# Retiming of slot-scheduled norm turns, sum-root finishes and softmax exponential/gate batches across ACT, DVE and PE

A Trainium2 kernel in raw Bass, reviewed for correctness before it was run.

## The reference

~~~python
import jax, jax.numpy as jnp
from jax import lax
import numpy as np
D_MODEL = 1024
BATCH = 1
SEQ = 1024
DEPTH = 1
DEC_BATCH = 1
DEC_SEQ = 32
PAST_LEN = 1024
CHUNK = 64
D_MIX = D_MODEL
D_RET = D_MIX // 2
H_RET = 4
DK_RET = D_RET // H_RET
DV_RET = DK_RET
D_CONV = D_MIX - D_RET
CONV_W = 3
D_IN = 4 * D_RET + 3 * D_CONV
ROPE_THETA = 10000.0
RMS_EPS = 1e-6
PEER_HEADS = 8
N_KEYS = 128
N_EXPERTS = N_KEYS * N_KEYS
PEER_TOPK = 16
D_KEY = 256
D_KEY_HALF = D_KEY // 2
PEER_BLOCK = 256
kernel_name = "hybrid_retention_shortconv_peer_stream_step"
def rms_scale(x):
    xf = x.astype(jnp.float32)
    return xf * lax.rsqrt(jnp.mean(xf * xf, axis=-1, keepdims=True) + RMS_EPS)
def rmsnorm(x, g):
    return (rms_scale(x) * g.astype(jnp.float32)).astype(x.dtype)
def retention_log_decay():
    return np.log1p(-np.exp2(-5.0 - np.arange(H_RET))).astype(np.float32)
def rotary(x, pos):
    half = x.shape[-1] // 2
    inv = ROPE_THETA ** (-jnp.arange(half, dtype=jnp.float32) / half)
    ang = pos.astype(jnp.float32)[:, None] * inv[None, :]
    cos = jnp.cos(ang).astype(x.dtype)
    sin = jnp.sin(ang).astype(x.dtype)
    x1, x2 = x[..., :half], x[..., half:]
    return jnp.concatenate([x1 * cos - x2 * sin, x1 * sin + x2 * cos], axis=-1)
def retention_block(state, q, k, v):
    L = q.shape[2]
    lg = jnp.asarray(retention_log_decay())
    idx = jnp.arange(L, dtype=jnp.float32)
    dist = jnp.abs(idx[:, None] - idx[None, :])
    intra_decay = jnp.exp(lg[:, None, None] * dist).astype(q.dtype)
    q_decay = jnp.exp(lg[:, None] * (idx + 1.0)).astype(q.dtype)
    k_decay = jnp.exp(lg[:, None] * (L - 1.0 - idx)).astype(q.dtype)
    chunk_decay = jnp.exp(lg * L).astype(q.dtype)
    scores = jnp.einsum('bhid,bhjd->bhij', q, k) * intra_decay
    o = (jnp.einsum('bhij,bhje->bhie', scores, v)
         + jnp.einsum('bhid,bhde->bhie', q * q_decay[..., None], state))
    new_state = (chunk_decay[:, None, None] * state
                 + jnp.einsum('bhjd,bhje->bhde', k * k_decay[..., None], v))
    return o, new_state
def retention(state, q, k, v):
    B, H, L, _ = q.shape
    if L <= CHUNK:
        return retention_block(state, q, k, v)
    n = L // CHUNK
    def to_chunks(t):
        return jnp.moveaxis(t.reshape(B, H, n, CHUNK, t.shape[-1]), 2, 0)
    def step(s, qkv):
        o, s_new = retention_block(s, qkv[0], qkv[1], qkv[2])
        return s_new, o
    s_fin, o = lax.scan(step, state, (to_chunks(q), to_chunks(k), to_chunks(v)))
    o = jnp.moveaxis(o, 0, 2).reshape(B, H, L, v.shape[-1])
    return o, s_fin
def short_conv(buf, u, w):
    L = u.shape[1]
    ext = jnp.concatenate([buf.astype(u.dtype), u], axis=1)
    y = w[0] * ext[:, 0:L]
    for j in range(1, CONV_W):
        y = y + w[j] * ext[:, j:j + L]
    return y, ext[:, L:]
def peer(x, wq, keys1, keys2, u_tab, v_tab):
    shp = x.shape
    xt = x.reshape(-1, shp[-1])
    T = xt.shape[0]
    n_blk = -(-T // PEER_BLOCK)
    pad = n_blk * PEER_BLOCK - T
    xt = jnp.pad(xt, ((0, pad), (0, 0))).reshape(n_blk, PEER_BLOCK, shp[-1])
    def block(xb):
        q = (xb @ wq).reshape(PEER_BLOCK, PEER_HEADS, 2, D_KEY_HALF)
        s1 = jnp.einsum('thd,hnd->thn', q[:, :, 0], keys1)
        s2 = jnp.einsum('thd,hnd->thn', q[:, :, 1], keys2)
        v1, i1 = lax.top_k(s1, PEER_TOPK)
        v2, i2 = lax.top_k(s2, PEER_TOPK)
        cand = (v1[..., :, None] + v2[..., None, :]).reshape(PEER_BLOCK, PEER_HEADS, PEER_TOPK * PEER_TOPK)
        cidx = (i1[..., :, None] * N_KEYS + i2[..., None, :]).reshape(PEER_BLOCK, PEER_HEADS, PEER_TOPK * PEER_TOPK)
        top_s, sel = lax.top_k(cand, PEER_TOPK)
        eidx = jnp.take_along_axis(cidx, sel, axis=-1)
        gate = jax.nn.softmax(top_s.astype(jnp.float32), axis=-1).astype(xb.dtype)
        act = jax.nn.gelu(jnp.einsum('td,thkd->thk', xb, u_tab[eidx]))
        return jnp.einsum('thk,thkd->td', gate * act, v_tab[eidx])
    out = lax.map(block, xt)
    return out.reshape(-1, shp[-1])[:T].reshape(shp)
def layer(x, ret_state, conv_buf, pos0, g_mix, w_in, conv_w, w_out, g_ffn, wq, keys1, keys2, u_tab, v_tab):
    B, L, _ = x.shape
    h = rmsnorm(x, g_mix)
    proj = h @ w_in
    q, k, v, g, gb, gc, hc = jnp.split(
        proj, [D_RET, 2 * D_RET, 3 * D_RET, 4 * D_RET, 4 * D_RET + D_CONV, 4 * D_RET + 2 * D_CONV], axis=-1)
    def heads(t):
        return t.reshape(B, L, H_RET, -1).transpose(0, 2, 1, 3)
    pos = pos0 + jnp.arange(L, dtype=jnp.int32)
    q = rotary(heads(q), pos) * (DK_RET ** -0.5)
    k = rotary(heads(k), pos)
    o, ret_new = retention(ret_state, q, k, heads(v))
    o = rms_scale(o).astype(x.dtype)
    o = o.transpose(0, 2, 1, 3).reshape(B, L, D_RET) * jax.nn.silu(g)
    conv_y, conv_new = short_conv(conv_buf, gc * hc, conv_w)
    c = gb * conv_y
    x = x + jnp.concatenate([o, c], axis=-1) @ w_out
    x = x + peer(rmsnorm(x, g_ffn), wq, keys1, keys2, u_tab, v_tab)
    return x, ret_new, conv_new
def setup_inputs(seed: int = 0) -> dict:
    key = jax.random.key(seed)
    ks = jax.random.split(key, 16)
    nrm = jax.random.normal
    f32 = jnp.float32
    return {
        "x_prompt": nrm(ks[0], (BATCH, SEQ, D_MODEL), f32),
        "x_sample": nrm(ks[1], (DEC_BATCH, DEC_SEQ, D_MODEL), f32),
        "state_ret": nrm(ks[2], (DEPTH, DEC_BATCH, H_RET, DK_RET, DV_RET), f32),
        "state_conv": nrm(ks[3], (DEPTH, DEC_BATCH, CONV_W - 1, D_CONV), f32),
        "norm_mix_g": 1.0 + 0.02 * nrm(ks[4], (DEPTH, D_MODEL), f32),
        "w_in": nrm(ks[5], (DEPTH, D_MODEL, D_IN), f32) * D_MODEL ** -0.5,
        "conv_w": nrm(ks[6], (DEPTH, CONV_W, D_CONV), f32) * CONV_W ** -0.5,
        "w_out": nrm(ks[7], (DEPTH, D_MIX, D_MODEL), f32) * D_MIX ** -0.5,
        "norm_ffn_g": 1.0 + 0.02 * nrm(ks[8], (DEPTH, D_MODEL), f32),
        "peer_wq": nrm(ks[9], (DEPTH, D_MODEL, PEER_HEADS * D_KEY), f32) * D_MODEL ** -0.5,
        "peer_keys1": nrm(ks[10], (DEPTH, PEER_HEADS, N_KEYS, D_KEY_HALF), f32) * D_KEY_HALF ** -0.5,
        "peer_keys2": nrm(ks[11], (DEPTH, PEER_HEADS, N_KEYS, D_KEY_HALF), f32) * D_KEY_HALF ** -0.5,
        "peer_u": nrm(ks[12], (DEPTH, N_EXPERTS, D_MODEL), f32) * D_MODEL ** -0.5,
        "peer_v": nrm(ks[13], (DEPTH, N_EXPERTS, D_MODEL), f32) * PEER_HEADS ** -0.5,
        "norm_final_g": 1.0 + 0.02 * nrm(ks[14], (D_MODEL,), f32),
    }
def reference(x_prompt, x_sample, state_ret, state_conv, norm_mix_g, w_in, conv_w, w_out,
              norm_ffn_g, peer_wq, peer_keys1, peer_keys2, peer_u, peer_v, norm_final_g):
    yp, ys = x_prompt, x_sample
    bp = x_prompt.shape[0]
    rp_list, cp_list, rs_list, cs_list = [], [], [], []
    for l in range(DEPTH):
        w = (norm_mix_g[l], w_in[l], conv_w[l], w_out[l], norm_ffn_g[l],
             peer_wq[l], peer_keys1[l], peer_keys2[l], peer_u[l], peer_v[l])
        r0 = jnp.zeros((bp, H_RET, DK_RET, DV_RET), x_prompt.dtype)
        c0 = jnp.zeros((bp, CONV_W - 1, D_CONV), x_prompt.dtype)
        yp, rp, cp = layer(yp, r0, c0, 0, *w)
        ys, rs, cs = layer(ys, state_ret[l].astype(x_sample.dtype), state_conv[l], PAST_LEN, *w)
        rp_list.append(rp)
        cp_list.append(cp)
        rs_list.append(rs)
        cs_list.append(cs)
    y_prompt = rmsnorm(yp, norm_final_g)
    y_sample = rmsnorm(ys, norm_final_g)
    new_state_ret_prompt = jnp.stack(rp_list)
    new_state_conv_prompt = jnp.stack(cp_list)
    new_state_ret_sample = jnp.stack(rs_list)
    new_state_conv_sample = jnp.stack(cs_list)
    return (y_prompt, y_sample, new_state_ret_prompt, new_state_conv_prompt, new_state_ret_sample, new_state_conv_sample)
_drawn_inputs = setup_inputs
def setup_inputs(seed=0):
    import zlib
    import numpy as np
    out = dict(_drawn_inputs(seed))
    spreads = {}
    factors = {'norm_ffn_g': 2.89, 'norm_final_g': 2.874}
    for name, (base, spread) in spreads.items():
        noise = np.random.default_rng([zlib.crc32(name.encode()), seed]).standard_normal(out[name].shape)
        drawn = base * np.exp(spread * noise) if base else spread * noise
        out[name] = __import__('jax').numpy.asarray(drawn.astype(out[name].dtype))
    for name, factor in factors.items():
        out[name] = (out[name] * factor).astype(out[name].dtype)
    return out
~~~

## The kernel before

This version passed the check below.

Parts that the change does not touch are left out, as marked.

~~~python
from contextlib import ExitStack
import concourse.bass as bass
from concourse import mybir
F32 = mybir.dt.float32
I32 = mybir.dt.int32
U32 = mybir.dt.uint32
ALU = mybir.AluOpType
ACT = mybir.ActivationFunctionType
AX_X = mybir.AxisListType.X
P = 128
D = 1024
KC = D // P
SEQ = 1024
DEC = 32
TOK = SEQ + DEC
TILES = SEQ // P
SAMPLE = TILES
H = 4
RET = H * P
CH = (D - RET) // P
PH = 8
BLK = 2 * PH
NK = 128
TOPK = 16
STEPS = PH * TOPK
QUADS = P // DEC
TOTAL = TILES * STEPS + STEPS // QUADS
RING = 7
BUFFERS = 3
UNIT = 256
RET_UNITS = 4 * RET // UNIT
CONV_UNITS = 3 * CH
EPS = 1e-6
LOWEST = -3.0e38
GROUPS = [(0, 1), (2, 3, 4), (5, 6, 7, SAMPLE)]
FIRST = -2 * STEPS
LAST = TOTAL + 16
FIRST_USE = [FIRST + 24, 48, 365]
RET_EVERY = [4, 3, 3]
CONV_EVERY = [4, 4, 4]
MIX_AT = [FIRST + 60, 130, 460]
MIX_EVERY = 21
PASS_EVERY = 16
SECOND_RET = [-139, -118, -114, -110, -106, 0, 1, 3]
SECOND_CONV = [14, 20, 6, 9]
SECOND_CONV_EVERY = [1, 1, 1, 1]
LATER = (4, 6, 7, SAMPLE)
LATER_AT = {4: (374, 11), 6: (654, 16), 7: (775, 10), SAMPLE: (856, 9)}
KEPT = RET // P
FIRST_ROOT = -121
CONSTS_AT = -165
QUADS_AT = 7 * STEPS + 64
QUADS_IN = 0
SPLIT = 2
def rows_of(t):
    return P if t < SAMPLE else DEC
def group_of(t):
    return [j for j, tiles in enumerate(GROUPS) if t in tiles][0]
def width(j):
    return sum(rows_of(t) for t in GROUPS[j])
def column(t):
    return P * (t - GROUPS[group_of(t)][0])
def place(t):
    return GROUPS[group_of(t)].index(t)
def first_use_at(j):
    return FIRST_USE[j]
def conv_at(j):
    return first_use_at(j) + RET_EVERY[j] * RET_UNITS * (1 if j == 0 else len(GROUPS[j])) + 5 * (j == 1)
def mix_at(t):
    return 5 if t == 1 else MIX_AT[group_of(t)] + MIX_EVERY * place(t)
def out_at(t):
    j = group_of(t)
    after = mix_at(SAMPLE) + 22 + 10 * place(t) if j == 2 else mix_at(t) + 22
    return max(after, conv_at(j) + CONV_EVERY[j] * CONV_UNITS + 2 + 10 * place(t))
def x_turn_at(t):
    if t < 2:
        return first_use_at(0) - 4 + 16 * t
    return {2: 40, 3: 45, 4: 48}.get(t, first_use_at(2) - 7 + 4 * place(t))
def x_root_at(t):
    return x_turn_at(t) - 3 if t < 2 else x1_root_at(1) if group_of(t) == 1 else x_turn_at(GROUPS[2][0]) - 3
def x1_root_at(t):
    return {1: out_at(1) + 11, 2: mix_at(4) + 16, 3: out_at(4) + 10, 5: out_at(6) + 10, 7: out_at(SAMPLE) + 10}.get(t, out_at(t) + 10)
def end_of(t):
    return min((t + 1) * STEPS, TOTAL)
def sum_root_at(t):
    return {0: mix_at(2) + 16}.get(t, end_of(t) + 3)
def residual_stays(t):
    return t < 4
def sums_before_x1(t):
    return t - 2
def outs_before_back(t):
    return sum(out_at(u) <= end_of(t) for u in range(TILES + 1))
def sums_before_out(t):
    return sum(end_of(u) < out_at(t) for u in range(TILES + 1))
TURNS = [(x_turn_at(t), t, "x") for t in range(TILES + 1)]
TURNS += [(33, 0, "xn"), (out_at(1) + 15, 1, "xn")]
for j in range(1, len(GROUPS)):
    TURNS += [(out_at(GROUPS[j][-1]) + 12 + 3 * place(t), t, "xn") for t in GROUPS[j]]
TURNS.sort()
def x_turn(t):
    return [x[1:] for x in TURNS].index((t, "x"))
def last_turn_at(j):
    return max(x[0] for x in TURNS if group_of(x[1]) == j and x[2] == "xn")
PASSES = [(0, 0, (0,), -130, 4, 0), (0, 1, (0,), 2, 16, 0), (0, 2, (0,), 13, 3, 1), (0, 3, (0,), 20, 3, 1)]
PASSES += [(0, h, (0, 1), 45 + 14 * (h - 4), 3, 0) for h in range(4, PH)]
PASSES += [(0, h, (1,), 97 + 8 * h, 3, 0) for h in range(4)]
for j in range(1, len(GROUPS)):
    PASSES += [(j, h, GROUPS[j], last_turn_at(j) + 5 + PASS_EVERY * h, 2, 0) for h in range(PH)]
ON_CHIP = {n: p[1] for n, p in enumerate(PASSES) if p[2] == (0,) or p[2] == (1,) and p[1] in (2, 3)}
SCORED = {(2, 3, 4): [(2, 0), (4, 2), (3, 7)], (5, 6, 7, SAMPLE): [(5, 0), (7, 2), (SAMPLE, 4), (6, 7)],
          (0, 1): [(0, 0), (1, 7)], (0,): [(0, 0)], (1,): [(1, 0)]}
SCORES = [(h, t) for _, h, tiles, *_ in PASSES for t, _ in SCORED[tiles]]
def head_of(m):
    j, h = PASSES[m][:2]
    return {0: 2, 2: 0}.get(h, h) if j == 1 else h
def queried_for(h, t):
    return 2 * (pass_of(h, t) + 1)
# ... lines 118 to 121 left out
SECOND_FIRST = [n for n, p in enumerate(PASSES) if p[0] == 1][0]
LEFT_WQ = 6
# ... lines 124 to 130 left out
def scores_at(h, t):
    return keys_at(h, t) + (1 if PASSES[pass_of(h, t)][4] > 2 else 2)
def choose_at(h, t):
    if (h, t) == (1, 0):
        return scores_at(h, t)
# ... lines 136 to 139 left out
CHOICES = sorted(SCORES, key=lambda c: choose_at(*c))
PROMPT = [c for c in CHOICES[1:] if c[1] not in LATER]
# ... lines 142 to 157 left out
def uses_of(j):
    out = []
    for u in range(RET_UNITS):
        if j == 0:
            out.append(("ret", u, 0, first_use_at(0) + RET_EVERY[0] * u))
            out.append(("ret", u, 1, SECOND_RET[u]))
            continue
        for i, t in enumerate(GROUPS[j]):
            out.append(("ret", u, t, first_use_at(j) + RET_EVERY[j] * (u * len(GROUPS[j]) + i)))
    for v in range(CONV_UNITS):
        if j == 0:
# ... lines 169 to 173 left out
USES = [uses_of(j) for j in range(len(GROUPS))]
USES_BEFORE = [sum(len(u) for u in USES[:j]) for j in range(len(GROUPS) + 1)]
# ... lines 176 to 183 left out
def bank_before(j, q):
    return max((p for p in range(q) if bank_index(j, p) == bank_index(j, q)), default=None)
def taken_after(j, q):
    kind, _, t, slot = USES[j][q]
# ... lines 188 to 203 left out
KEPT_CONV = 4
STREAM = sorted(
    [(USES[j][use_at(j, "ret", u, GROUPS[j][0])][3], 0, "ret", j, u) for j in range(1, len(GROUPS)) for u in range(RET_UNITS)]
    + [(USES[j][use_at(j, "ChB"[2 * i % 3], 2 * i)][3], 0, "conv", j, i) for j in range(1, len(GROUPS)) for i in range(CONV_UNITS // 2)]
    + [(USES[0][use_at(0, "ChB"[2 * i % 3], 2 * i, 0)][3], 0, "conv", 0, (0, i)) for i in range(CONV_UNITS // 2)]
    + [(USES[0][use_at(0, "ChB"[2 * i % 3], 2 * i, 1)][3], 0, "conv", 0, (1, i)) for i in range(KEPT_CONV // 2, CONV_UNITS // 4)]
    + [(out_at(GROUPS[1][0]) + KEPT, 0, "wout", 1, 0)]
    + [(out_at(GROUPS[j][0]) + KEPT + 2, 0, "wout", j, 1) for j in range(1, len(GROUPS))]
    + [(p[3], 1, "wq", n, p[1]) for n, p in enumerate(PASSES) if n not in ON_CHIP])
ITEM = {x[2:]: i for i, x in enumerate(STREAM)}
HELD = ITEM["wout", 1, 0]
ITEM["wout", 2, 0] = HELD
def buffers():
    out = [i % BUFFERS for i in range(HELD + 1)]
    left = [(HELD + 1) % BUFFERS, (HELD + 2) % BUFFERS]
    return out + [left[i % 2] for i in range(len(STREAM) - HELD - 1)]
BUFFER = buffers()
def item_before(i):
    return max((p for p in range(i) if BUFFER[p] == BUFFER[i]), default=None)
def loads_to(i):
    return sum(BUFFER[p] == BUFFER[i] for p in range(i + 1))
def batches_of(t):
    if t == 0:
        return [(h, h) for h in range(PH)]
    if t == 1:
        return [(0, 0), (1, 1), (2, 3), (4, 7)]
    if t in (2, 5):
        return [(0, 1), (2, 3), (4, 5), (6, 7)]
    if t == SAMPLE:
        return [(0, 7)]
    if t == 6:
        return [(0, 1), (2, 3), (4, 7)]
    return [(0, 3), (4, 7)]
GATES = sorted(((t, first, last) for t in range(TILES + 1) for first, last in batches_of(t)),
               key=lambda b: pick(b[2], b[0]))
def gates_ready(t, h):
    return [n for n, b in enumerate(GATES) if b[0] == t and b[1] <= h <= b[2]][0] + 1
def layer_kernel(nc, xT, x, w_ret, w_conv, w_out, wq, keysT, uv, g_mix, g_ffn, g_fin, conv_par,
                 ret_state, cos_sin, decay_p, decay_s, edge_p, edge_s, block_decay, ident, sel, iota,
                 y, out_ret_p, out_ret_s, out_conv_p, out_conv_s):
    with ExitStack() as ctx:
        def sb(name, shape, dt=F32):
            return ctx.enter_context(nc.sbuf_tensor(name, shape, dt))
        def sem(name):
            return ctx.enter_context(nc.semaphore(name))
        wide = max(width(j) for j in range(len(GROUPS)))
        ring = sb("ring", [P, RING, 2 * D])
        w_out_sb = sb("w_out_sb", [P, KEPT, D])
        keys_sb = sb("keys_sb", [P, BLK, NK])
        stream = sb("stream", [P, BUFFERS, 2 * D])
        xn_in = sb("xn_in", [P, KC * wide])
        qkvg = sb("qkvg", [P, 3, 4 * RET])
        conv_out = sb("conv_out", [P, CH, wide])
        conv_tmp = sb("conv_tmp", [P, 2, wide + 4])
        turn = sb("turn", [P, 2 * D])
        gatedT_s = sb("gatedT_s", [P, H, DEC])
        qT = sb("qT", [P, 4 * P])
        scores = sb("scores", [P, 2, NK])
        pairs_left = sb("pairs_left", [P, 2, 2 * NK])
        top_v = sb("top_v", [P, 2, TOPK])
        top_i = sb("top_i", [P, 2, TOPK], U32)
        top_f = sb("top_f", [P, 2, TOPK])
        best_v = sb("best_v", [P, TOPK])
        best_i = sb("best_i", [P, TOPK], U32)
        half_i = sb("half_i", [P, TOPK, 2], U32)
        half_f = sb("half_f", [P, TOPK, 2])
        pick_f = sb("pick_f", [P, TOPK])
# ... lines 271 to 308 left out
        QW = D // QUADS
        last = stream[:, 0, :]
        spread = last[:, 0:4 * 224].rearrange("p (b c) -> p b c", b=4)
        sel_sb = spread[:, 3, 96:P]
        sel_gate = last[:, 1024:1024 + 2 * DEC].rearrange("p (b c) -> p b c", b=2)
        same_token = last[:, 1152:1152 + P]
        g_fin_last = last[:, 1280:1280 + QW]
        y_last = last[:, 1536:1536 + QW]
        squares_last = last[:, 1792:1792 + QW]
        def xn_of_group(j):
            return xn_in[:, 0:KC * width(j)].rearrange("p (k c) -> p k c", k=KC)
# ... lines 320 to 357 left out
        FIRST_PARTS = [(0, D // 2), (D // 2, 3 * D // 4), (3 * D // 4, D)]
# ... lines 359 to 368 left out
        expert_sum = ctx.enter_context(nc.psum_tensor("expert_sum", [P, D], F32))
        x1_ps = ctx.enter_context(nc.psum_tensor("x1_ps", [P, D], F32))
        tp = ctx.enter_context(nc.psum_tensor("tp", [P, 2, 512], F32))
        mm = ctx.enter_context(nc.psum_tensor("mm", [P, 2, 512], F32))
# ... lines 373 to 431 left out
        TAKEN = dict(act=act_took, dve=dve_took)
# ... lines 433 to 455 left out
        CONSTS = [
# ... lines 457 to 487 left out
        def _(sp):
# ... lines 489 to 504 left out
            def load_x_ahead(t):
                n, j = rows_of(t), group_of(t)
                yield mix_at(1) + 20 if t == 4 else first_use_at(j) - (26 if t < 5 else 32)
                if residual_stays(t):
                    if t == 2:
# ... lines 510 to 517 left out
                else:
                    sp.wait_ge(x1_ready, GROUPS[j][0])
                    sp.wait_ge(xnT_copied, 2 * turns_before(first_use_at(j) - 32))
                if t == SAMPLE:
                    sp.wait_ge(sum_started, 3)
# ... lines 523 to 581 left out
            def load_consts():
# ... lines 583 to 612 left out
                load_pieces(third_wq[0], wq[4], third_wq_in)
                yield mix_at(1) + 3
                sp.wait_ge(rotated, 2)
                load_pieces(fourth_wq[0][:1], wq[6][:, 0:H, :], fourth_wq_in)
# ... lines 617 to 626 left out
            def load_x(t):
# ... lines 628 to 634 left out
                elif t in (4, 7):
                    yield end_of(t - 4) + 2
                    sp.wait_ge(sum_started, sums_before_x1(t))
                    wait(sp, xn_placed, t - 4)
                else:
                    yield mix_at(SAMPLE) + 20
                    sp.wait_ge(gated, SAMPLE + 1)
                sp.dma_start(x1_of(t)[0:n, :], x[rows, :]).then_inc(x_in[t], 16)
            def load_cs(t):
                if t < 2:
                    return
                n, r = rows_of(t), place(t)
                yield mix_at(t) - (16 if r else 10)
                sp.wait_ge(rotated, t)
                if t == 2:
# ... lines 650 to 668 left out
            def store_states():
# ... lines 670 to 673 left out
                sp.dma_start(out_conv_s, new_tail[:, :, 1, :]).then_inc(tails_out, 16)
                yield mix_at(SAMPLE) + 20
                sp.wait_ge(gated, TILES + 1)
                sp.dma_start(out_ret_p, state_p[:, :, :]).then_inc(state_out, 16)
# ... lines 678 to 689 left out
        def _(pool):
            for g in range(TOTAL):
                t, k = tile_of(g)
                if t == SAMPLE:
# ... lines 694 to 703 left out
                else:
                    pool.wait_ge(projected, use_at(0, "ret", g, 1) + 1)
                late = g - (TOTAL - SPLIT)
                if late >= 0:
                    pool.wait_ge(split_idx, 2)
# ... lines 709 to 718 left out
        def _(act):
# ... lines 720 to 722 left out
            def norm(t):
                n, r = rows_of(t), t
                root = 10 + place(t)
                yield x_root_at(t) - (0 if t < 2 else (8, 6, 3)[place(t)] if t < 5 else 9 - 2 * place(t))
                x_loaded(act, t)
                wait(act, x1_ready, (0, 1, GROUPS[2][0])[group_of(t)])
# ... lines 729 to 769 left out
            def retention(t):
                n, r, j = rows_of(t), t, group_of(t)
                at = mix_at(t)
                yield at
                act.wait_ge(act_took, taken(j, use_at(j, "ret", RET_UNITS - 1, t))[1])
# ... lines 775 to 839 left out
            def queries():
                for m, (j, h, tiles, *_) in enumerate(PASSES):
                    yield copy_at(m)
                    act.wait_ge(silu_done, sum(mix_at(t) < copy_at(m) for t in range(TILES + 1)))
                    w = pass_width(m)
                    if m == 0:
                        for s in range(2):
                            act.wait_ge(queried, s + 1)
                            act.activation(queryT(m, s), query_bank(m, s), ACT.Copy).then_inc(query_copied, 1)
                        continue
                    act.wait_ge(queried, 2 * (m + 1))
                    act.wait_ge(first_keyed, 2)
                    wait(act, keyed, score(h, tiles[0]) - 1)
                    if w <= 2 * P:
                        act.activation(qT[:, :].rearrange("p (s c) -> p s c", s=2)[:, :, 0:w],
                                       mm[:, PASSES[m][5], :].rearrange("p (s c) -> p s c", s=2)[:, :, 0:w],
                                       ACT.Copy).then_inc(query_copied, 1)
                    else:
                        for s in range(2):
                            act.activation(queryT(m, s), query_bank(m, s), ACT.Copy).then_inc(query_copied, 1)
            def score_copies():
                for c, (h, t) in enumerate(SCORES):
                    if c == 0:
                        continue
                    n = rows_of(t)
                    yield scores_at(h, t)
                    act.wait_ge(keyed, c)
                    if t not in LATER:
                        wait(act, scores_read, prompt(h, t))
                    scored = tp[0:n, c % 2, 0:2 * NK].rearrange("p (s k) -> p s k", s=2)
                    if PASSES[pass_of(h, t)][2] == (0,):
                        act.wait_ge(first_rooted, 1)
                        act.activation(scores_of(t, h), scored, ACT.Copy, scale=stat[:, 5:6]).then_inc(keyed_copied, 1)
                        continue
                    act.activation(scores_of(t, h)[0:n, :, :], scored, ACT.Copy).then_inc(keyed_copied, 1)
            def exponentials():
                for t, first, last in GATES:
                    n = rows_of(t)
                    yield choose_at(last, t) + (5 if (t, last) == (0, 3) else 6)
                    act.wait_ge(exp_in, pick(last, t) + 1)
                    g = gate[0:n, t % 5, first * TOPK:(last + 1) * TOPK]
                    if (t, last) == (0, 0):
                        act.wait_ge(first_rooted, 1)
                        act.activation(g, g, ACT.Exp, scale=stat[:, 5:6]).then_inc(exp_done, 1)
                        continue
                    act.activation(g, g, ACT.Exp).then_inc(exp_done, 1)
            def quads():
                yield QUADS_AT
                y_stored(act, 6)
                act.wait_ge(xn_ready, SAMPLE + 1)
                for q in range(QUADS):
                    act.activation(xn[q * DEC:(q + 1) * DEC, SAMPLE % 2, :], turned_of(SAMPLE)[0:DEC, :],
                                   ACT.Copy).then_inc(quads_xn, 1)
            def finish(t):
                n = rows_of(t)
                yield end_of(t)
                if t == SAMPLE:
                    act.activation(stat[:, 8:9], eps_sb[:, :], ACT.Sqrt).then_inc(last_table, 1)
                    yield end_of(t) + 3
                    act.wait_ge(last_table, 1)
                    act.wait_ge(slot_free, end_of(t))
                    act.activation(squares_last, last_bank, ACT.Square,
                                   accum_out=stat[:, 6:7]).then_inc(sum_squared, 1)
                    act.wait_ge(last_sum, 1)
                    act.activation(stat[:, 7:8], x1_ps[:, 0:1], ACT.Sqrt, bias=eps_sb[:, :],
                                   scale=1.0 / D).then_inc(sum_squared, 1)
                    act.wait_ge(y_ready, t + 1)
                    for q in range(2, QUADS):
                        store_quarter(act, q)
                    return
                act.wait_ge(slot_free, end_of(t))
                act.activation(sum_T[t][:, :, :], expert_sum[:, :].rearrange("p (k t) -> p k t", k=KC),
                               ACT.Copy).then_inc(sum_copied, 1)
                yield end_of(t) + 3
                act.wait_ge(sum_back, t + 1)
                act.activation(xn[0:n, t % 2, :], x1_ps[0:n, :], ACT.Square,
# ... lines 916 to 927 left out
            def selected(k):
                act.activation(sel_gate[:, k % 2, :], sel_sb, ACT.Copy,
                               scale=gate[:, QUADS_IN, k:k + 1]).then_inc(weighed, 1)
            for g in range(TOTAL):
                t, k = tile_of(g)
                d = dots[:, g % RING:g % RING + 1]
# ... lines 934 to 940 left out
                if t == SAMPLE:
# ... lines 942 to 945 left out
                    act.activation(spread[:, k % 3, 96:P], sel_gate[:, k % 2, :], ACT.Copy,
                                   scale=d).then_inc(scaled, 1)
                    if g + 1 < TOTAL:
                        selected(k + 1)
                    advance(programs, g)
# ... lines 951 to 960 left out
                advance(programs, g)
            for slot in range(TOTAL, LAST + 1):
                advance(programs, slot)
        @block.tensor
        def _(pe):
# ... lines 966 to 986 left out
            def projection(j):
                xnj = xn_of_group(j)
                w = width(j)
                for q, (kind, unit, t, slot) in enumerate(USES[j]):
# ... lines 991 to 995 left out
                    elif j:
                        by_act, by_dve = taken_all(j - 1)
                        pe.wait_ge(act_took, by_act)
                        pe.wait_ge(dve_took, by_dve)
                        pe.wait_ge(query_copied, copied(max(m for m, p in enumerate(PASSES) if p[3] < first_use_at(j)
                                                            and (p[5] == 1 or pass_width(m) > 2 * P))))
                    if before is None and j and bank_index(j, q) in (3, 4):
# ... lines 1003 to 1056 left out
            def retention(t):
                n, r, j = rows_of(t), t, group_of(t)
                at = mix_at(t)
                yield at + 3
                if r == 0:
# ... lines 1062 to 1155 left out
            def turn_round(c):
# ... lines 1157 to 1165 left out
                scores_left_tp(scores_before(slot))
                retained = [t0 for t0 in range(TILES + 1) if mix_at(t0) + 15 <= slot]
                if retained:
                    pe.wait_ge(ret_squared, max(retained) + 1)
                for i in range(2):
                    yield slot + i
# ... lines 1172 to 1213 left out
            def scoring():
                for c, (h, t) in enumerate(SCORES):
# ... lines 1216 to 1226 left out
                    pe.wait_ge(xnT_copied, 2 * turns_before(keys_at(h, t)))
                    scores_left_tp(max(c - 1, 1))
                    retained = [t0 for t0 in range(TILES + 1) if mix_at(t0) + 15 <= keys_at(h, t)]
                    pe.wait_ge(ret_squared, max(retained) + 1)
                    at = column(t) - column(PASSES[m][2][0])
                    for s in range(2):
# ... lines 1233 to 1242 left out
            def back(t):
                yield end_of(t) + 1
                if t == SAMPLE:
                    pe.wait_ge(y_ready, t)
# ... lines 1247 to 1266 left out
            def rstd_row():
                yield first_use_at(0) + 2 * RET_EVERY[0] - 1
                pe.wait_ge(x_scaled, 2)
                pe.matmul(x1_ps[:, 0:P], ones, rstd_diag, start=True, stop=True).then_inc(first_row, 1)
# ... lines 1271 to 1275 left out
            for slot in range(FIRST, 0):
                advance(programs, slot)
            for g in range(TOTAL):
                advance(programs, g)
                t, k = tile_of(g)
# ... lines 1281 to 1295 left out
                        ins = pe.matmul(expert_sum[:, c * P:c * P + n], x1_of(t)[0:n, c * P:(c + 1) * P],
                                        ident_sb[0:n, 0:n], is_transpose=True, start=(c % 4 == 0), stop=False,
                                        skip_group_check=True)
                    if t < SAMPLE:
                        ins.then_inc(sum_started, 1)
                pe.wait_ge(scaled, g + 1)
                if t == SAMPLE:
                    if g >= TOTAL - SPLIT:
                        pe.wait_ge(last_v_in[g - (TOTAL - SPLIT)], 16)
                    spread_sum(spread[:, k % 3, :], P, ring[:, g % RING, D:], False, g + 1 == TOTAL).then_inc(slot_free, 1)
                    continue
                for c in range(KC):
                    ins = pe.matmul(expert_sum[:, c * P:(c + 1) * P], ring[:, g % RING, D + c * P:D + (c + 1) * P],
                                    ident_sb[:, :], is_transpose=True, start=False, stop=(g + 1 == end_of(t)),
                                    skip_group_check=True)
                ins.then_inc(slot_free, 1)
            for slot in range(TOTAL, LAST + 1):
                advance(programs, slot)
        @block.vector
        def _(dve):
            done = [0]
            def op(ins):
                ins.then_inc(dve_op, 1)
                done[0] += 1
            def settle():
                dve.wait_ge(dve_op, done[0])
            dve.memset(eps_sb[:, :], EPS).then_inc(eps_set, 1)
            dve.memset(state_p[:, :, :], 0.0).then_inc(state_set, 1)
            op(dve.memset(new_tail[:, :, 0, :], 0.0))
            def norm(t):
                n, r, j, c = rows_of(t), t, group_of(t), x_turn(t)
                yield x_turn_at(t) - 1
                if r == 0:
                    op(dve.memset(ones, 1.0))
                    for i in range(2):
                        if i == 0:
                            dve.wait_ge(g_mix_in, 16)
                        dve.wait_ge(xnT_ready, i + 1)
                        dve.tensor_tensor(xn_of_group(0)[:, i * 4:(i + 1) * 4, 0:P],
                                          tp[:, i, :].rearrange("p (h c) -> p h c", h=4),
                                          bc(g_mix_sb[:, i * 4:(i + 1) * 4], 2, P), ALU.mult).then_inc(xnT_copied, 1)
                    dve.wait_ge(x_rooted, 1)
                    dve.reciprocal(first_rstd, stat[:, 10:11]).then_inc(x_scaled, 1)
                    dve.wait_ge(x_scaled, 1)
                    dve.wait_ge(ident_in, 16)
                    settle()
                    dve.tensor_scalar(rstd_diag, ident_sb[:, :], first_rstd, None, ALU.mult).then_inc(x_scaled, 1)
                    yield first_use_at(0) + 2 * RET_EVERY[0]
                    dve.wait_ge(first_row, 1)
                    dve.wait_ge(xnT_copied, 2)
                    dve.tensor_tensor(first_hat, xn_of_group(0)[:, :, 0:P], bc(x1_ps[:, 0:P], 1, KC),
                                      ALU.mult).then_inc(first_hat_ready, 1)
                    return
                dve.wait_ge(x_rooted, r + 1)
                op(dve.reciprocal(stat[0:n, 9:10], stat[0:n, 10 + place(t):11 + place(t)]))
                settle()
                for i in range(2):
                    cols = slice(i * D // 2, (i + 1) * D // 2)
                    dve.tensor_scalar(x_hat_of(t)[0:n, cols], x_of(t)[0:n, cols], stat[0:n, 9:10], None,
                                      ALU.mult).then_inc(x_scaled, 1)
                for i in range(2):
                    yield x_turn_at(t) + 2 + i
                    wait(dve, projected, USES_BEFORE[j])
                    if j > 1:
                        dve.wait_ge(queried, 2 * passes_before(first_use_at(j)))
                    dve.wait_ge(xnT_ready, 2 * c + i + 1)
                    dve.tensor_tensor(xn_of_group(j)[:, i * 4:(i + 1) * 4, column(t):column(t) + n],
                                      tp[:, i, :].rearrange("p (h c) -> p h c", h=4)[:, :, 0:n],
                                      bc(g_mix_sb[:, i * 4:(i + 1) * 4], 2, n), ALU.mult).then_inc(xnT_copied, 1)
            def conv(j):
                for t, c in channels_of(j):
                    w, sample = width(j) if j else P, SAMPLE in GROUPS[j]
                    first = P * (t or 0)
                    prompt = w - DEC * sample
                    length = prompt + (2 + DEC) * sample
                    pieces = [(0, prompt, 0), (prompt, w, 2)] if sample else [(0, w, 0)]
                    qc, qh, qb = (use_at(j, kind, 3 * c + i, t) for i, kind in enumerate("ChB"))
                    behind = 4 if t != 1 else 1
                    yield USES[j][qh][3] + behind
                    if j == 0 and c == 0:
                        dve.wait_ge(par_in, 16)
                    if j == 1 and c == 0:
                        dve.wait_ge(queried, queried_for(3, 1))
                    settle()
                    op(dve.tensor_copy(taps[:, 0:2], new_tail[:, c, 0, :]))
                    if sample:
                        op(dve.tensor_copy(taps[:, prompt + 2:prompt + 4], par[:, c, 3:5]))
                    dve.wait_ge(projected, USES_BEFORE[j] + qh + 1)
                    dve.wait_ge(act_took, taken(j, qc)[1])
                    for a, b, shift in pieces:
                        ins = dve.tensor_tensor(taps[:, 2 + a + shift:2 + b + shift], bank_of(j, qh)[:, a:b],
                                                gate_c[:, a:b], ALU.mult)
                        if b < w:
# ... lines 1389 to 1415 left out
            def retention(t):
                n, r, j = rows_of(t), t, group_of(t)
                at = mix_at(t)
                edge = edge_s_sb if t == SAMPLE else edge_p_sb
                decay = decay_s_sb if t == SAMPLE else decay_p_sb
# ... lines 1421 to 1429 left out
                else:
                    dve.wait_ge(cs_in, 16 * max(r, 1))
                cs = cs_of(t)
                dve.wait_ge(act_took, taken(j, use_at(j, "ret", 3, t))[1])
# ... lines 1434 to 1515 left out
            def place_xn(t):
                yield end_of(t - 1) - 6
                y_stored(dve, t - 2)
                root = 14 + t
                dve.scalar_tensor_tensor(xn[:, t % 2, :], x1_of(t), stat[:, root:root + 1], g_ffn_sb[:, :],
                                         ALU.mult, ALU.mult).then_inc(xn_placed, 1)
            def best16(values, indices, s, rest, read=None):
                op(dve.max(values[:, 0:8], s))
                settle()
                op(dve.max_index(indices[:, 0:8], values[:, 0:8], s))
# ... lines 1526 to 1529 left out
                else:
                    ins.then_inc(scores_read, 1)
                    dve.wait_ge(scores_read, read)
                op(dve.max(values[:, 8:16], rest))
                settle()
                op(dve.max_index(indices[:, 8:16], values[:, 8:16], rest))
            def first_choice():
                yield choose_at(0, 0)
                half = TOPK // 2
                few = left[:, 0:half * half]
                few_hot = pairs_left[:, 0, 0:2 * half * half]
                for s in range(2):
                    dve.wait_ge(first_keyed, s + 1)
                    values, scored = top_v[:, s, 0:half], tp[:, s, 0:NK]
                    op(dve.max(values, scored))
                    settle()
                    op(dve.max_index(top_i[:, s, 0:half], values, scored))
# ... lines 1547 to 1555 left out
                settle()
                op(dve.max(best_v[:, 0:half], few))
                settle()
                op(dve.max_index(best_i[:, 0:half], best_v[:, 0:half], few))
# ... lines 1560 to 1574 left out
                for s in range(2):
                    values, scored, rest = top_v[:, s, :], tp[:, s, 0:NK], left[:, s * NK:(s + 1) * NK]
                    dve.match_replace(rest, values[:, 0:8], scored, LOWEST).then_inc(first_read, 1)
                    dve.wait_ge(first_read, s + 1)
                    op(dve.max(values[:, 8:16], rest))
                    settle()
                    op(dve.max_index(top_i[:, s, 8:16], values[:, 8:16], rest))
# ... lines 1582 to 1589 left out
                settle()
                op(dve.max(best_v[:, part], left))
                settle()
                op(dve.max_index(best_i[:, part], best_v[:, part], left))
# ... lines 1594 to 1610 left out
            def choices():
                for h, t in CHOICES[1:]:
                        n, c, at = rows_of(t), score(h, t), choose_at(h, t)
                        tv, ti, tf, bv, bi = top_v[0:n], top_i[0:n], top_f[0:n], best_v[0:n], best_i[0:n]
                        for s in range(2):
# ... lines 1616 to 1622 left out
                        op(dve.tensor_tensor(pairs[0:n], bc(tv[:, 0, :], 2, TOPK), bc(tv[:, 1, :], 1, TOPK), ALU.add))
                        op(dve.tensor_single_scalar(tf[:, 0, :], ti[:, 0, :], float(NK), ALU.mult))
                        op(dve.tensor_copy(tf[:, 1, :], ti[:, 1, :]))
                        settle()
                        yield at + 3
                        best16(bv, bi, pairs[0:n].rearrange("p i j -> p (i j)"), left[0:n])
                        settle()
                        yield at + 4
                        if (h, t) == (0, GROUPS[1][0]):
                            dve.wait_ge(queried, queried_for(2, 1))
                        dve.tensor_tensor(gate[0:n, t % 5, h * TOPK:(h + 1) * TOPK], bv,
                                          bv[:, 0:1].broadcast_to([n, TOPK]), ALU.subtract).then_inc(exp_in, 1)
                        op(dve.tensor_single_scalar(half_i[0:n, :, 0], bi, 4, ALU.logical_shift_right))
                        op(dve.tensor_single_scalar(half_i[0:n, :, 1], bi, 15, ALU.bitwise_and))
                        settle()
                        op(dve.tensor_copy(half_f[0:n], half_i[0:n]))
                        settle()
                        hot3 = hot[0:n].rearrange("p (a b) -> p a b", b=TOPK)
                        hot4 = hot[0:n].rearrange("p (k s b) -> p k s b", k=TOPK, s=2)
                        op(dve.tensor_tensor(hot3, bc(iota_sb[0:n, :], 1, 2 * TOPK),
                                             bc(half_f[0:n].rearrange("p k s -> p (k s)"), 2, TOPK), ALU.is_equal))
                        settle()
                        yield at + 5
                        op(dve.tensor_tensor(hot4, hot4, bc(tf, 1, TOPK), ALU.mult))
                        settle()
                        op(dve.tensor_reduce(pick_f[0:n], hot[0:n].rearrange("p (k b) -> p k b", k=TOPK), AX_X, ALU.add))
                        settle()
                        dve.tensor_copy(idx[0:n, t % 5, h * TOPK:(h + 1) * TOPK], pick_f[0:n]).then_inc(chosen, 1)
            def gates():
                for b, (t, first, last) in enumerate(GATES):
                    n, heads = rows_of(t), last - first + 1
                    yield choose_at(last, t) + 8
                    dve.wait_ge(exp_done, b + 1)
                    g = gate[0:n, t % 5, first * TOPK:(last + 1) * TOPK].rearrange("p (h k) -> p h k", k=TOPK)
                    op(dve.tensor_reduce(reduced[0:n, 0, 0:heads], g, AX_X, ALU.add))
                    settle()
                    op(dve.reciprocal(reduced[0:n, 1, 0:heads], reduced[0:n, 0, 0:heads]))
                    settle()
                    dve.tensor_tensor(g, g, bc(reduced[0:n, 1, 0:heads], 2, TOPK), ALU.mult).then_inc(gate_ready, 1)
            def quads():
                yield QUADS_AT
                dve.wait_ge(queried, 2 * len(PASSES))
                dve.memset(spread[:, :, 0:96], 0.0).then_inc(last_zeroed, 1)
                dve.memset(spread[:, :, P:], 0.0).then_inc(last_zeroed, 1)
                steps = STEPS // QUADS
                dve.wait_ge(chosen, PH * (TILES + 1))
                dve.wait_ge(gate_ready, len(GATES))
                for q in range(QUADS):
                    rows, cols = slice(q * DEC, (q + 1) * DEC), slice(q * steps, (q + 1) * steps)
                    dve.tensor_copy(idx[rows, QUADS_IN, 0:steps], idx[0:DEC, SAMPLE % 5, cols]).then_inc(quads_idx, 1)
                    dve.tensor_copy(gate[rows, QUADS_IN, 0:steps], gate[0:DEC, SAMPLE % 5, cols]).then_inc(quads_gate, 1)
                dve.wait_ge(quads_idx, QUADS)
                for h in range(2):
                    dve.tensor_scalar(split_rows[:, h, :], idx[:, QUADS_IN, steps - SPLIT:steps], 2.0, float(h),
                                      ALU.mult, ALU.add).then_inc(split_idx, 1)
            def finish(t):
                n = rows_of(t)
                yield sum_root_at(t) + 2
                dve.wait_ge(sum_squared, 2 * t + 2)
                if t == SAMPLE:
                    dve.reciprocal(stat[:, 7:8], stat[:, 7:8]).then_inc(sum_stat, 1)
                    dve.wait_ge(sum_stat, t + 1)
                    dve.scalar_tensor_tensor(y_last, last_bank, stat[:, 7:8], g_fin_last,
# ... lines 1686 to 1697 left out
            for slot in range(FIRST, 0):
                advance(programs, slot)
            for g in range(TOTAL):
                t, k = tile_of(g)
                if k == 0:
# ... lines 1703 to 1712 left out
                advance(programs, g)
            for slot in range(TOTAL, LAST + 1):
                advance(programs, slot)
_OUTS = [("y", (TOK, D)), ("ret_p", (P, H, P)), ("ret_s", (P, H, P)), ("conv_p", (P, CH, 2)), ("conv_s", (P, CH, 2))]
def constants():
# ... lines 1718 to 1736 left out
    sel = np.tile(np.eye(DEC, dtype=f), (QUADS, 1))
    iota = np.tile(np.arange(TOPK, dtype=f), (P, 1))
    return dict(cos_sin=cos_sin, decay_p=dp, decay_s=ds, edge_p=ep, edge_s=es, ident=eye, sel=sel, iota=iota), (cp, cs)
def kernel(x_prompt, x_sample, state_ret, state_conv, norm_mix_g, w_in, conv_w, w_out, norm_ffn_g, peer_wq,
# ... lines 1741 to 1770 left out
    for name, v in data.items():
        v = np.ascontiguousarray(v)
        arrays[f"in_{name}"] = v
        aps[name] = nc.dram_tensor(f"in_{name}", v.shape, mybir.dt.from_np(v.dtype), kind="ExternalInput").ap()
    outs = [nc.dram_tensor(f"out_{n}", s, F32, kind="ExternalOutput").ap() for n, s in _OUTS]
# ... lines 1776 to 1786 left out
~~~

## The change

The kernel runs every engine against one slot clock, and this edit moves several side jobs to slots where their inputs should already be there. Tile 2's normalisation and transpose go to slot 41. The PSUM copies of the last group's turns go one slot later, and most final-norm square roots move from `end_of(t) + 3` to `end_of(t) + 6`. Exponential slots are gathered in `exp_at`; tile 3's last batch runs 14 slots after its choice, and each gate normalisation comes at least three slots after its exponential. Arithmetic, buffers and semaphores stay the same.

~~~diff
--- before.py
+++ after.py
@@ -74,17 +74,17 @@
     return max(after, conv_at(j) + CONV_EVERY[j] * CONV_UNITS + 2 + 10 * place(t))
 def x_turn_at(t):
     if t < 2:
         return first_use_at(0) - 4 + 16 * t
-    return {2: 40, 3: 45, 4: 48}.get(t, first_use_at(2) - 7 + 4 * place(t))
+    return {2: 41, 3: 45, 4: 48}.get(t, first_use_at(2) - 7 + 4 * place(t))
 def x_root_at(t):
     return x_turn_at(t) - 3 if t < 2 else x1_root_at(1) if group_of(t) == 1 else x_turn_at(GROUPS[2][0]) - 3
 def x1_root_at(t):
     return {1: out_at(1) + 11, 2: mix_at(4) + 16, 3: out_at(4) + 10, 5: out_at(6) + 10, 7: out_at(SAMPLE) + 10}.get(t, out_at(t) + 10)
 def end_of(t):
     return min((t + 1) * STEPS, TOTAL)
 def sum_root_at(t):
-    return {0: mix_at(2) + 16}.get(t, end_of(t) + 3)
+    return {0: mix_at(2) + 16, 3: end_of(3) + 3, SAMPLE: TOTAL + 3}.get(t, end_of(t) + 6)
 def residual_stays(t):
     return t < 4
 def sums_before_x1(t):
     return t - 2
@@ -235,8 +235,10 @@
         return [(0, 1), (2, 3), (4, 7)]
     return [(0, 3), (4, 7)]
 GATES = sorted(((t, first, last) for t in range(TILES + 1) for first, last in batches_of(t)),
                key=lambda b: pick(b[2], b[0]))
+def exp_at(t, last):
+    return choose_at(last, t) + {(0, 3): 5, (3, 7): 14}.get((t, last), 6)
 def gates_ready(t, h):
     return [n for n, b in enumerate(GATES) if b[0] == t and b[1] <= h <= b[2]][0] + 1
 def layer_kernel(nc, xT, x, w_ret, w_conv, w_out, wq, keysT, uv, g_mix, g_ffn, g_fin, conv_par,
                  ret_state, cos_sin, decay_p, decay_s, edge_p, edge_s, block_decay, ident, sel, iota,
@@ -874,9 +876,9 @@
                     act.activation(scores_of(t, h)[0:n, :, :], scored, ACT.Copy).then_inc(keyed_copied, 1)
             def exponentials():
                 for t, first, last in GATES:
                     n = rows_of(t)
-                    yield choose_at(last, t) + (5 if (t, last) == (0, 3) else 6)
+                    yield exp_at(t, last)
                     act.wait_ge(exp_in, pick(last, t) + 1)
                     g = gate[0:n, t % 5, first * TOPK:(last + 1) * TOPK]
                     if (t, last) == (0, 0):
                         act.wait_ge(first_rooted, 1)
@@ -1323,9 +1325,9 @@
             dve.memset(state_p[:, :, :], 0.0).then_inc(state_set, 1)
             op(dve.memset(new_tail[:, :, 0, :], 0.0))
             def norm(t):
                 n, r, j, c = rows_of(t), t, group_of(t), x_turn(t)
-                yield x_turn_at(t) - 1
+                yield x_turn_at(t) - (0 if t == 2 else 1)
                 if r == 0:
                     op(dve.memset(ones, 1.0))
                     for i in range(2):
                         if i == 0:
@@ -1353,9 +1355,9 @@
                     cols = slice(i * D // 2, (i + 1) * D // 2)
                     dve.tensor_scalar(x_hat_of(t)[0:n, cols], x_of(t)[0:n, cols], stat[0:n, 9:10], None,
                                       ALU.mult).then_inc(x_scaled, 1)
                 for i in range(2):
-                    yield x_turn_at(t) + 2 + i
+                    yield x_turn_at(t) + (3 if j == 2 else 2) + i
                     wait(dve, projected, USES_BEFORE[j])
                     if j > 1:
                         dve.wait_ge(queried, 2 * passes_before(first_use_at(j)))
                     dve.wait_ge(xnT_ready, 2 * c + i + 1)
@@ -1650,9 +1652,9 @@
                         dve.tensor_copy(idx[0:n, t % 5, h * TOPK:(h + 1) * TOPK], pick_f[0:n]).then_inc(chosen, 1)
             def gates():
                 for b, (t, first, last) in enumerate(GATES):
                     n, heads = rows_of(t), last - first + 1
-                    yield choose_at(last, t) + 8
+                    yield max(exp_at(t, last) + 3, choose_at(last, t) + 8)
                     dve.wait_ge(exp_done, b + 1)
                     g = gate[0:n, t % 5, first * TOPK:(last + 1) * TOPK].rearrange("p (h k) -> p h k", k=TOPK)
                     op(dve.tensor_reduce(reduced[0:n, 0, 0:heads], g, AX_X, ALU.add))
                     settle()
~~~

## The check

The check is the build for the chip, then a run in the instruction-level simulator with its race detector on. The run must end, and the outputs must be finite and agree with the reference within bounds. The ways it can end:

A. it passes
B. a data race: two accesses to the same memory (SBUF, PSUM or DRAM) that nothing orders, a PSUM bank conflict among them
C. a semaphore race: a wait that different increments can meet, or an increment or clear that is not ordered with a wait and can change what the wait sees
D. deadlock or hang: instructions wait on each other for ever, whether the build finds the cycle, the simulator stops, or the run times out
E. NaN or inf turns up in an output or on the way
F. wrong values: finite, but they differ from the reference by more than the check allows
G. a read of memory that was never written or still holds another tile's data, or an access out of bounds
H. the build refuses the kernel: no space, an operand or instruction that the hardware rules do not allow, or a check of the builder such as low-precision accumulation
I. the chip stops the program with an error

## The review, before the run

The edit changes only `yield` slots. No wait value or increment changes in the diff. What can break is the order inside one engine's stream, counts derived from slots, and a stall that outruns the seven-slot ring.

**Tile 2's turn: least trust.** `out_at(1)` is max(5+22, -140) = 27, so tile 1's "xn" turn is at 42. `TURNS` keeps its order: 33, 41, 42, 45, 48.
- The turns now overlap. With `yield slot + i`, PE does tile 2 at 41 and 42 and tile 1's xn at 42 and 43.
- DVE copies tile 2 out of `tp` at 43 and 44, formerly 42 and 43.
- `xnT_copied` is one counter, so tile 2's copies must precede xn 1's. If xn 1's copies follow the same +2+i pattern on DVE (44, 45), slot 44 holds tile 2's second copy and xn 1's first. This is right if `norm` runs first within the slot.
- The xn copy and the program lists are not shown. On DVE, an xn copy at +1+i, or listed before `norm`, would deadlock.
- PE stalled at 42 on DVE slot 44 is not a deadlock in itself: the ring lets gathers run to about slot 48.

**Slot-derived counts.** `scores_before` and `turns_before` could change if a scoring fell at 40 or 41. Head 3's pass starts at 20 at rate 3, ending near 26 with keys near 27. The next pass starts at 45. The counts appear unchanged.

**`x_hat` reuse.** Tile 2's hat is written at 41 and tile 3's at 44, the slot of tile 2's second copy; `norm(2)` before `norm(3)` keeps that ordered.
- In group 2 the turns are 358, 362, 366 and 370, and copies become 361/362, 365/366, 369/370 and 373/374.
- `norm(6)` now writes its hat at 361, before tile 5's second copy has confirmed PE's second read. One shared hat buffer would therefore be a race.
- All four group-2 inputs are squared ahead and share one root slot, 355. Tiles from 4 on are reloaded by `load_x`, which points to hats made in place, one buffer each.
- The old code already had this overlap for tiles 3 and 4: copies at 47/48, next hat at 47.
- `stat[0:n, 9:10]` is overwritten only by later DVE work in the same queue.

**Group 2 projection.** Tiles are first used at 365, 368, 371 and 374, and second copies are at 362, 366, 370 and 374. The sample tile meets its copy in the same slot. PE can wait there, because DVE's slot 374 does not need PE's slot 374.

**`sum_root_at`.** `x1_ps` is now held until DVE slot `end_of(t) + 8`.
- `out_at` is -150, 27, 175, 185, 195, 545, 555, 565, 575. None falls within eight slots after 256, 384, 640, 768, 896 or 1024.
- Tile 3 and the sample keep their old slots. Tile 0 already held the bank until 148.
- Tile 7 finishes at 1032, before `back(SAMPLE)` waits `y_ready` at 1057.
- `place_xn` waits for the store of `t - 2` more than 100 slots later.
- `sum_squared` stays in order, since each root precedes the next tile's square.

**Exponentials and gates.** `exp_at` leaves (0, 3) at +5 and sends (3, 7) to +14. Every other gate moves from +8 to +9.
- (3, 7) is chosen near 350, so exp is near 364 and gate near 367. Head 4 of tile 3 is used at 384 + 64 = 448.
- The next batch, tile 4 heads 0–3, has exp at 374 + 33 + 6 = 413, so `GATES` stays monotone and the `exp_done` count `b + 1` still matches.
- Tight ones include tile 2 (6, 7), gate near 352 for use at 352, and tile 5 (0, 1), near 639 for use at 640. A slip of one or two slots only stalls ACT: its exp is already issued, and DVE can run ahead within the ring.
- Sample gates land at 928, before `QUADS_AT` = 960.

**Numerics, shapes, space.** Untouched, and no instruction is new.

Chances: A 78%, B 6%, C 4%, D 8%, E 0.5%, F 2%, G 0.5%, H 0.5%, I 0.5%.
Forecast: A.

## The result

The version failed with a data race.

~~~text
RaceCondition: Single-core race (core 0)
WRITE(stat) without proper synchronization with prior op READ(stat) which is DVE instruction #1842, but this WRITE is only synchronized with DVE instructions through #1841.
Prior Instruction I-27531 : DVE TensorScalarPtr out=[dt.float32@qkvg_set+4608:[[6144, 128], [1, 512]]] in=[dt.float32@qkvg_set+4608:[[6144, 128], [1, 512]], dt.float32@stat_set+9:[[24, 128], [1, 1]]] op0=AluOpType.mult reverse0=False op1=AluOpType.bypass reverse1=False apply_transpose=False is_tensor_scalar_addr=False is_scalar_tensor_tensor=False is_tensor_tensor_scan=False negate_second_output=False  update:S[x_scaled]++1
Current Instruction I-27545 : DVE Reciprocal wait:S[x_rooted]>=7 out=[dt.float32@stat_set+9:[[24, 128], [1, 1]]] in=[dt.float32@stat_set+11:[[24, 128], [1, 1]]]  update:S[dve_op]++1
~~~

## The repair

A later version passed the same check. Against the failing version:

~~~diff
--- before.py
+++ after.py
@@ -1343,18 +1343,19 @@
                     settle()
                     dve.tensor_scalar(rstd_diag, ident_sb[:, :], first_rstd, None, ALU.mult).then_inc(x_scaled, 1)
                     yield first_use_at(0) + 2 * RET_EVERY[0]
                     dve.wait_ge(first_row, 1)
                     dve.wait_ge(xnT_copied, 2)
                     dve.tensor_tensor(first_hat, xn_of_group(0)[:, :, 0:P], bc(x1_ps[:, 0:P], 1, KC),
                                       ALU.mult).then_inc(first_hat_ready, 1)
                     return
                 dve.wait_ge(x_rooted, r + 1)
+                dve.wait_ge(x_scaled, 2 * r)
                 op(dve.reciprocal(stat[0:n, 9:10], stat[0:n, 10 + place(t):11 + place(t)]))
                 settle()
                 for i in range(2):
                     cols = slice(i * D // 2, (i + 1) * D // 2)
                     dve.tensor_scalar(x_hat_of(t)[0:n, cols], x_of(t)[0:n, cols], stat[0:n, 9:10], None,
                                       ALU.mult).then_inc(x_scaled, 1)
                 for i in range(2):
                     yield x_turn_at(t) + (3 if j == 2 else 2) + i
                     wait(dve, projected, USES_BEFORE[j])
~~~

## Why

**The fault.** `stat[:, 9:10]` is one scratch column shared on DVE by the `norm` of every tile from 1 on. Each tile from 1 on writes it with `op(dve.reciprocal(stat[0:n, 9:10], ...))`. Two `dve.tensor_scalar` instructions then read it as their scalar and increment `x_scaled`. In the failing version no wait that `norm` places ahead of the next tile's reciprocal counts those reads. `settle()` waits on `dve_op`, which these two reads do not increment.

**Which tiles.** The current instruction waits for `x_rooted]>=7`. By `dve.wait_ge(x_rooted, r + 1)` that is tile 6, and its input at `stat_set+11` is `10 + place(6)` with place 1. The prior instruction reads `stat_set+9` and updates `x_scaled`, so it is one of tile 5's two scalings. Its output at `qkvg_set+4608`, 512 columns wide, fits the second half of a row that starts at 4096.

**How the order was lost.** Tile 5's `x_turn_at` is 365 - 7 = 358, and tile 6's is 362, so `norm(6)` starts at 361.

- Before the change, tile 5's copies out of `tp` stood at 358 + 2 = 360 and at 361. They wait for `xnT_ready`, which PE raises after turning the hats, so they returned knowledge of the scalings to DVE by accident.
- After `yield x_turn_at(t) + (3 if j == 2 else 2) + i`, they stand at 361 and 362. The second copy now follows tile 6's reciprocal in DVE's stream.
- If the first copy still precedes the reciprocal within slot 361, DVE knows of the first half only. That matches "only synchronized with DVE instructions through #1841" against a read at #1842.

The same spacing recurs at tiles 7 and SAMPLE: copies at 365/366 and 369/370, starts at 365 and 369. One report is shown, so nothing is known of those pairs.

**The repair.** The added line is `dve.wait_ge(x_scaled, 2 * r)`, ahead of the reciprocal. Tile 0 increments `x_scaled` twice (`first_rstd` and `rstd_diag`), and each later tile twice. The tiles reach this point in order, so 2r means that all reads of tiles 0 to r-1 are done. For tile 6 that is 12, which includes tile 5's second half.

This is a real cure: the order no longer depends on the slots of the copies. It cannot hang, because DVE has already issued all 2r increments by then. The shown repair contains nothing else. The later copy slot stays, and the changes to tile 2's turn and `sum_root_at` act at other slots. The gate of batch (3, 7) is less clear: it stood eight slots after a choice that the review puts near 350, and it moved to near 367. If it fell between tile 5's scalings and slot 361 before, its `op` and `settle()` were a second accidental cover; the line that fixes the slot is left out.

**Not settled.** The PE waits in `turn_round` are left out, so the return path through `xnT_ready` is inferred, as is the order of programs within slot 361. If #1842 were instead tile 5's first half, #1841 would be its settled reciprocal. The fault and the repair would be the same.

Tiles 3 and 4 have the failing spacing in both versions: copies at 47/48, start at 47. Yet the earlier version passed and this report names tile 6. Some other wait must order that pair, such as a `settle()` of another program after a later `op`. Which one is not shown.

## On a chip

Harm on a chip looks unlikely, because the Trainium skill describes the DVE's queue as in-order, and here an earlier instruction reads what a later one overwrites. Its VectorE page describes a pipe flush after each op, but adds that a next op that is not held starts earlier, so the flush is not a fence. That page's measured same-engine staleness is for a read after a write and vanishes with one op in between. Nothing shown measures a write after a read, so this is inference, not proof of safety.

## The review in hindsight

The review came within a line of the fault. It wrote that "`norm(6)` now writes its hat at 361, before tile 5's second copy has confirmed PE's second read", with the right slots, but applied this only to the hat buffer.

The step that went wrong was "`stat[0:n, 9:10]` is overwritten only by later DVE work in the same queue". It took queue order on DVE as synchronisation. The kernel shows otherwise: `settle()` stands between dependent DVE instructions in many places, and tile 0's branch has `dve.wait_ge(x_scaled, 1)` between two DVE instructions. Asking which semaphore the two `tensor_scalar` reads increment, and which DVE wait covers it before the next reciprocal, gives `x_scaled` and, in the printed `norm`, no DVE wait on it after tile 0.

The remark that "The old code already had this overlap for tiles 3 and 4" is true, but clears nothing. A pass there shows that something ordered that pair, not that the pattern is safe. Race was given 6%.

## What to carry to other kernels

When work moves to another slot, list every scratch location its neighbours share and name the wait that orders each reuse. A wait meant for something else may have been doing that job.
Two DVE instructions are not ordered for the race detector by their place in the queue, even when the later one only overwrites what the earlier one read. Check that the writer's engine has waited on the semaphore the reader increments, at a count that includes the reader, or on something later that implies it, as a `settle()` after a later `op` does; a `settle()` whose last counted instruction comes before the reader does not cover it.
The same overlap passing elsewhere proves nothing until the wait that orders it there has been found.
